# A change to a kernel

A Trainium2 kernel in raw Bass. Each change is traced through the code before it is run; then its result is given, and at the end why.

## The inputs

From the reference program:

~~~python
D_MODEL = 1024
BATCH = 1
SEQ = 1024
DEPTH = 1
DEC_BATCH = 8
DEC_SEQ = 1
PAST_LEN = 8192
PAGE_SIZE = 128
E_CONV = D_MODEL
E_POOL = D_MODEL
CONV_WIDTH = 31
CONV_BUF = CONV_WIDTH - 1
POOL_WINDOWS = (2, 4, 8, 16)
N_POOL_GROUPS = len(POOL_WINDOWS)
POOL_GROUP = E_POOL // N_POOL_GROUPS
POOL_BUF = max(POOL_WINDOWS) - 1
N_BRANCH = 2
D_IN = 3 * E_CONV + 2 * E_POOL + N_BRANCH * D_MODEL
RMS_EPS = 1e-6
LN_EPS = 1e-5
kernel_name = "conv_pool_gated_hybrid_step"
_drawn_inputs = setup_inputs
def setup_inputs(seed: int = 0) -> dict:
    key = jax.random.key(seed)
    ks = jax.random.split(key, 24)
    f32 = jnp.float32
    nrm = lambda k, s, sc: jax.random.normal(k, s, f32) * sc
    return {
        "x_prompt": nrm(ks[0], (BATCH, SEQ, D_MODEL), 1.0),
        "x_sample": nrm(ks[1], (DEC_BATCH, DEC_SEQ, D_MODEL), 1.0),
        "state_conv": nrm(ks[2], (DEPTH, DEC_BATCH, CONV_BUF, E_CONV), 1.0),
        "state_pool": nrm(ks[3], (DEPTH, DEC_BATCH, POOL_BUF, E_POOL), 1.0),
        "c_prompt": nrm(ks[4], (BATCH, D_MODEL), 1.0),
        "c_sample": nrm(ks[5], (DEC_BATCH, D_MODEL), 1.0),
        "w_ada": nrm(ks[6], (DEPTH, D_MODEL, 3 * D_MODEL), 0.5 * D_MODEL ** -0.5),
        "b_ada": nrm(ks[7], (DEPTH, 3 * D_MODEL), 0.01),
        "g_norm": 1.0 + nrm(ks[8], (DEPTH, D_MODEL), 0.02),
        "w_in": nrm(ks[9], (DEPTH, D_MODEL, D_IN), D_MODEL ** -0.5),
        "w_dw": nrm(ks[10], (DEPTH, CONV_WIDTH, E_CONV), CONV_WIDTH ** -0.5),
        "b_dw": nrm(ks[11], (DEPTH, E_CONV), 0.01),
        "ln_g": 1.0 + nrm(ks[12], (DEPTH, E_CONV), 0.02),
        "ln_b": nrm(ks[13], (DEPTH, E_CONV), 0.01),
        "w_a_out": nrm(ks[14], (DEPTH, E_CONV, D_MODEL), E_CONV ** -0.5),
        "w_grp": nrm(ks[15], (DEPTH, N_POOL_GROUPS, POOL_GROUP, POOL_GROUP), POOL_GROUP ** -0.5),
        "pool_scale": 1.0 + nrm(ks[16], (DEPTH, E_POOL), 0.1),
        "w_b_out": nrm(ks[17], (DEPTH, E_POOL, D_MODEL), E_POOL ** -0.5),
        "w_out": nrm(ks[18], (DEPTH, D_MODEL, D_MODEL), D_MODEL ** -0.5),
        "g_final": 1.0 + nrm(ks[19], (D_MODEL,), 0.02),
    }
def setup_inputs(seed=0):
    import zlib
    import numpy as np
    out = dict(_drawn_inputs(seed))
    spreads = {}
    factors = {'b_ada': 4.135,
     'g_norm': 2.839,
     'b_dw': 8.0,
     'ln_g': 8.0,
     'ln_b': 8.0,
     'pool_scale': 5.896,
     'g_final': 2.836}
    for name, (base, spread) in spreads.items():
        noise = np.random.default_rng([zlib.crc32(name.encode()), seed]).standard_normal(out[name].shape)
        drawn = base * np.exp(spread * noise) if base else spread * noise
        out[name] = __import__('jax').numpy.asarray(drawn.astype(out[name].dtype))
    for name, factor in factors.items():
        out[name] = (out[name] * factor).astype(out[name].dtype)
    return out
~~~

## The kernel

This version passes the check below. Parts that the changes do not touch are left out, as marked.

~~~python
from contextlib import ExitStack
import concourse.bass as bass
from concourse import mybir
F32 = mybir.dt.float32
F32R = mybir.dt.float32r
ACT = mybir.ActivationFunctionType
ALU = mybir.AluOpType
AX_X = mybir.AxisListType.X
P = 128
D = 1024
SEQ = 1024
NSAMP = 8
TOK = SEQ + NSAMP
CHUNKS = 3
CW = TOK // CHUNKS
KT = D // P
PAIRS = KT // 2
CONV_W = 31
CONV_BUF = CONV_W - 1
# ... lines 20 to 22 left out
NMOD = 1 + NSAMP
ADA_CHUNK = 512
ADA_BLOCKS = ADA_CHUNK // P
# ... lines 26 to 29 left out
TOKB = CW // TOKBS
# ... lines 31 to 37 left out
FIRST_JOBS = [("merge_a", 0), ("merge_a", 1), ("merge_b", 0), ("merge_b", 1)]
JOB_B = len(FIRST_JOBS)
# ... lines 40 to 42 left out
PAIR_ORDER = [
# ... lines 44 to 49 left out
N = len(PAIR_ORDER)
PAIR_OF = {pair: n for n, pair in enumerate(PAIR_ORDER)}
# ... lines 52 to 55 left out
STORED = {"conv_z": "silu_z", "merge_a": "sig_a", "merge_b": "sig_b"}
STORES = [n for n, (kind, _) in enumerate(PAIR_ORDER) if kind in STORED]
# ... lines 58 to 73 left out
ITEMS = item_table()
LAST = len(ITEMS)
AT = {item: q for q, item in enumerate(ITEMS)}
# ... lines 77 to 80 left out
    for q, (form, n) in enumerate(ITEMS):
# ... lines 82 to 95 left out
        slot = AT["P3", PAIR_OF["pool_in", g]] + 2
# ... lines 97 to 104 left out
POOL_OUT_AT = {(g, x): slot for slot, (g, x, step) in POOL_STEPS.items() if step == "out"}
POOL_HI_AT = {slot + 1: gx for gx, slot in POOL_OUT_AT.items()}
POOL_LO_AT = {slot + 3: gx for gx, slot in POOL_OUT_AT.items()}
# ... lines 108 to 113 stand in the diff
    for slot in range(LAST + 1):
        form, n = ITEMS[slot - 1] if slot else ("", 0)
        kind = PAIR_ORDER[n][0]
        if form in ("P5", "P3") or (kind == "glu_value" and form in ("P2", "P4")) or form == "MIX":
            clock = max(clock, late + slot * SLOT_COST)
            clock += COST["mix" if form == "MIX" else "half"]
            if kind == "glu_value" and form in ("P5", "P3"):
                clock += COST["half"]
        clock += COST["lo"]
        if slot in POOL_STEPS:
# ... lines 124 to 138 stand in the diff
            left[x] -= 1
            clock += cost
            last_x = x
# ... lines 142 to 144 left out
    while left[0] + left[1]:
        x = 1 - last_x if left[1 - last_x] else last_x
        rest.append((g, x))
        left[x] -= 1
        last_x = x
    return taps, rest
TAPS, REST_TAPS = tap_table()
# ... lines 152 to 157 stand in the diff
POOL_EXT_AT = {POOL_OUT_AT[g, 1] + 9: g for g in range(PAIRS)}
B_STORE_AT = {AT["MIX", n] + 9: gx for n, gx in MIX_IN.items()}
WARM_SUMS = 14
# ... lines 161 to 164 left out
WARM_FIRST = 4
WARM_FINAL = 6
SUMS_0_AT = 5
# ... lines 168 to 173 stand in the diff
    return 2 + s + 1 if s < JOB_B else s + 1
def raw_count(s):
    return 16 * (s // 2 + 1) if s < JOB_B else 16 * (s // 2)
def build(nc, t):
    with ExitStack() as ctx:
# ... lines 179 to 187 left out
        hf = at("hf", [2 * KT, TOK], F32, zone_h)
        gr = at("gr", [2 * KT, TOK], F32R, zone_g)
        gf = at("gf", [2 * KT, TOK], F32, zone_g)
        bf = at("bf", [KT, TOK], F32, zone_b)
# ... lines 192 to 203 left out
        conv_y = place("conv_y", [2, TOK], F32)
        conv_u = place("conv_u", [2, CONV_BUF + TOK], F32)
# ... lines 206 to 219 left out
        row_mean = place("row_mean", [TOK], F32)
        stage_lo = place("stage_lo", [2, TOK], F32)
# ... lines 222 to 227 left out
        par_all = place("par_all", [PAIRS, 2, N_PAR], F32)
# ... lines 229 to 236 left out
        mod = place("mod", [6, ADA_BLOCKS, NMOD], F32)
# ... lines 238 to 248 left out
        G_NORM, LN_G, LN_B, G_FINAL = range(4)
# ... lines 250 to 287 left out
        def sem(name):
            return ctx.enter_context(nc.semaphore(name))
# ... lines 290 to 300 left out
        b_loaded = [sem(f"b_loaded{i}") for i in range(3)]
        sigb_loaded = [sem(f"sigb_loaded{i}") for i in range(4)]
        y_loaded = [sem(f"y_loaded{i}") for i in range(4)]
# ... lines 304 to 306 left out
        stage_free = [sem(f"stage_free{i}") for i in range(4)]
        y_free = sem("y_free")
        conv_state_stored = sem("conv_state_stored")
        pool_state_stored = sem("pool_state_stored")
# ... lines 311 to 328 left out
        h_lo_done = sem("h_lo_done")
        h_full_done = sem("h_full_done")
# ... lines 331 to 339 left out
        pe_done = sem("pe_done")
# ... lines 341 to 345 left out
        item_done = sem("item_done")
# ... lines 347 to 349 left out
        c11_out = sem("c11_out")
        c12_out = sem("c12_out")
        c21_out = sem("c21_out")
        c22_out = sem("c22_out")
# ... lines 354 to 359 stand in the diff
        p_ready = sem("p_ready")
        p_hi_done = sem("p_hi_done")
        p_lo_done = sem("p_lo_done")
        y_summed = sem("y_summed")
        b_hi_done = sem("b_hi_done")
        b_lo_done = sem("b_lo_done")
# ... lines 366 to 389 left out
        dve_chain = sem("dve_chain")
        block = ctx.enter_context(nc.Block())
        @block.sync
        def _(sp):
            for n in range(4):
                sp.dma_start(bf[:, 2 * n:2 * n + 2, :], t["x_t"][:, 2 * n:2 * n + 2, :]).then_inc(x_loaded[n], 16)
# ... lines 396 to 404 left out
            sp.dma_start(par_all[:], t["par"]).then_inc(par_loaded, 16)
# ... lines 406 to 415 left out
            def store_y(g):
                for x in range(2):
                    sp.wait_ge(conv_done, 2 * g + x + 1)
                sp.dma_start(t["y_conv"][:, 2 * g:2 * g + 2], conv_y[:]).then_inc(y_free, 16)
            def state_moves(q):
                if q in CONV_STORE_AT:
                    g = CONV_STORE_AT[q]
                    sp.wait_ge(u_ready, 4 * g + 2)
                    sp.dma_start(t["conv_p"][:, 2 * g:2 * g + 2], conv_u[:, :, SEQ:SEQ + CONV_BUF]).then_inc(conv_state_stored, 16)
                    sp.dma_start(t["conv_s"][:, 2 * g:2 * g + 2], ext_conv[:, :, 1:CONV_W, :]).then_inc(conv_state_stored, 16)
# ... lines 426 to 430 left out
                if q in POOL_STORE_AT:
                    g = POOL_STORE_AT[q]
                    sp.wait_ge(u_ready, 4 * g + 4)
                    sp.dma_start(t["pool_p"][:, 2 * g:2 * g + 2], pool_u[:, :, 1 + SEQ:POOL_MAX + SEQ]).then_inc(pool_state_stored, 16)
# ... lines 435 to 440 left out
                if q in B_STORE_AT and B_STORE_AT[q][0] + 1 < PAIRS:
                    g, x = B_STORE_AT[q]
                    sp.wait_ge(mix_out, 2 * g + x + 1)
                    sp.dma_start(t["b"][:, 2 * g + x:2 * g + x + 1], stage_lo[:, x:x + 1, :]).then_inc(stage_free[x], 16)
# ... lines 445 to 447 left out
            for q in range(LAST):
# ... lines 449 to 462 left out
                elif form == "P4":
# ... lines 464 to 467 left out
            for q in range(LAST, LAST + 4):
                sp.wait_ge(item_lo, q - 3)
                s, half = (q - LAST) % 2, (q - LAST) // 2
# ... lines 471 to 500 stand in the diff
            load_main(JOB_B + 5)
            sp.wait_ge(y_sq_summed, KT - 1)
            sp.dma_start(hf[:, 0:KT, :], t["silu_z"]).then_inc(siluz_loaded, 16)
            for s in range(JOB_B + 6, JOB_A + 2):
                load_main(s)
            sp.wait_ge(pe_done, JOB_A)
            sp.dma_start(gf[:, KT:KT + 2, :], t["sig_a"][:, 0:2]).then_inc(siga_loaded[0], 16)
            sp.dma_start(gate_raw[:], t["w_ada"][4]).then_inc(gate_loaded, 16)
            load_main(JOB_A + 2)
            sp.dma_start(gf[:, KT + 2:2 * KT, :], t["sig_a"][:, 2:KT]).then_inc(siga_loaded[1], 16)
# ... lines 511 to 516 left out
            sp.wait_ge(pe_done, JOB_OUT)
            sp.dma_start(hf[:, 0:2, :], t["x_t"][:, 0:2]).then_inc(xres_loaded[0], 16)
            load_main(JOB_OUT + 3)
            sp.dma_start(hf[:, 2:KT, :], t["x_t"][:, 2:KT]).then_inc(xres_loaded[1], 16)
            for s in range(JOB_OUT + 4, JOBS):
                load_main(s)
            for n, (c, m0, m1) in enumerate(OUT_PARTS):
                sp.wait_ge(y_out_ready, n + 1)
                sp.dma_start(t["y"][:, m0:m1, cols(c)], hf[:, KT + m0:KT + m1, cols(c)]).then_inc(out_stored, 16)
            sp.wait_ge(out_stored, 16 * len(OUT_PARTS))
            sp.wait_ge(conv_state_stored, 32 * PAIRS)
            sp.wait_ge(pool_state_stored, 32 * PAIRS)
        @block.gpsimd
        def _(pool):
            nc.gpsimd.memset(c_act[:], 0.0).then_inc(c_padded, 1)
            nc.gpsimd.memset(ones[:], 1.0 / D)
# ... lines 533 to 538 stand in the diff
                    pool.wait_ge(item_done, AT["P1", 2 * c - 8] + 1)
                first = FIRST_PAIR_BLOCK + 4 * c
                tiles0, tiles1 = (t["w_main"][first + x:first + 4:2].rearrange("a p c -> p a c") for x in range(2))
# ... lines 542 to 547 left out
                pool.dma_start(s1, a22, accum_op=ALU.add).then_inc(sum_added, 16)
                pool.dma_start(s3, a11, accum_op=ALU.add).then_inc(sum_added, 16)
# ... lines 550 to 552 left out
                pool.dma_start(s2, a11, accum_op=ALU.add).then_inc(sum_added, 16)
                pool.wait_ge(sum_added, 64 * c + 48)
                pool.dma_start(s4, s2).then_inc(sum_copied, 16)
# ... lines 556 to 561 stand in the diff
                quad = slice(k % QUADS * QUAD, (k % QUADS + 1) * QUAD)
                return nc.tensor.matmul(bank[quad, :], c_act[:, k, :], w[:, k, :], start=(k < QUADS), stop=(k >= KT - QUADS),
                                        tile_position=(0, k % QUADS * QUAD))
            def modulation_turn(bank, rows):
                for j in range(ADA_BLOCKS):
                    last = nc.tensor.matmul(bank[:, j * NMOD:(j + 1) * NMOD], rows[:, j * P:(j + 1) * P], pick[:], start=True, stop=True)
# ... lines 568 to 681 left out
            def t_product(q, bank, form, start=False):
# ... lines 683 to 685 left out
                block_product(q, bank, tr[:, j, 0], tr[:, j, 1], start=start).then_inc(item_done, 1)
            for q in range(LAST):
                form, n = ITEMS[q]
                pe.wait_ge(item_lo, q + 1)
                if form == "P1":
# ... lines 691 to 694 left out
                    else:
                        pe.wait_ge(c21_out, n - 1)
                    if n - 1 in MIX_IN:
                        pe.wait_ge(mix_out, sum(m < n for m in MIX_IN))
                    block_product(q, bank_a(n), hr[:, 0:KH, HALVES[0]], hr[:, KT:KT + KH, HALVES[0]], start=True).then_inc(item_done, 1)
# ... lines 700 to 708 left out
                if form == "P2":
                    pe.wait_ge(seeded, n + 1)
                    block_product(q, bank_b, hr[:, KH:KT, HALVES[0]], hr[:, KT + KH:2 * KT, HALVES[0]]).then_inc(item_done, 1)
# ... lines 712 to 717 left out
                if form == "P3":
                    pe.wait_ge(c22_out, n + 1)
                    block_product(q, bank_c, hr[:, KH:KT, HALVES[1]], hr[:, KT + KH:2 * KT, HALVES[1]]).then_inc(item_done, 1)
                if form == "MIX":
                    g, x = MIX_IN[n]
                    pe.wait_ge(p_lo_done, 2 * g + 2)
                    pe.wait_ge(c21_out, n)
                    pe.wait_ge(c12_out, n)
                    block_product(q, bank_a(n - 1), pool_p[:, 0:2, HALVES[0]], pool_p[:, 2:4, HALVES[0]], n_k=2, start=True)
                    block_product(q, bank_c, pool_p[:, 0:2, HALVES[1]], pool_p[:, 2:4, HALVES[1]], n_k=2, start=True).then_inc(item_done, 1)
            def job(s_par, hi, lo, after_k=None, before_k=None):
                for k in range(KT):
                    if before_k:
                        before_k(k)
                    last = k_step(s_par, k, slice(k * P, (k + 1) * P), hi[k], lo[k], KT)
# ... lines 733 to 740 stand in the diff
                    token_sums(aux[:, 0, 0:CW], row_mean[:, cols(2)], mean_done)
            def var_sums(k):
                if k == 2:
# ... lines 744 to 750 left out
            def job_pairs(first, count, hi, lo):
                for s in range(first, first + count):
                    pe.wait_ge(w_lo_done, lo_count(s))
                    pe.wait_ge(dve_evac, s - 1 - JOB_B)
                    job(s % 2, hi, lo)
            def b_step(s, k):
                return k_step(s % 2, k, slice(k * P, (k + 1) * P), b_hi[k], b_lo[k], KT)
            pe.wait_ge(c11_out, N)
            pe.wait_ge(c21_out, N)
            pe.wait_ge(item_lo, LAST + 2)
            for k in range(KH):
                pe.wait_ge(b_lo_done, k + 1)
                for s in range(JOB_B, JOB_B + 2):
# ... lines 764 to 770 stand in the diff
                for k in range(KH, KT):
                    pe.wait_ge(b_lo_done, k + 1)
                    last = b_step(s, k)
                    if s == JOB_B:
                        mean_third(k)
                last.then_inc(pe_done, 1)
            for s in range(JOB_B + 2, JOB_B + 4):
                pe.wait_ge(w_lo_done, lo_count(s))
                pe.wait_ge(dve_evac, s - 1 - JOB_B)
                job(s % 2, b_hi, b_lo, after_k=var_sums if s == JOB_B + 3 else None)
            job_pairs(JOB_B + 4, 4, b_hi, b_lo)
            a_hi = [br[:, k, :] for k in range(KT)]
            a_lo = [hr[:, k, :] for k in range(KT)]
            def single(s, hi, lo, before_k=None):
                pe.wait_ge(w_lo_done, lo_count(s))
                pe.wait_ge(dve_evac, s - 1 - JOB_B)
# ... lines 787 to 799 left out
            gate_turn(0)
            gate_chunk(1)
            single(JOB_A + 4, a_hi, a_lo)
# ... lines 803 to 809 stand in the diff
            def token_columns(c, rows):
                for b in range(TOKBS):
                    for n, row in enumerate(rows):
                        t0 = c * CW + b * TOKB
                        last = nc.tensor.matmul(aux[0:TOKB, c % 2, b:b + 1], row[:, t0:t0 + TOKB], ones[:, 0:1],
                                                start=(n == 0), stop=(n == len(rows) - 1))
# ... lines 816 to 823 left out
            def last_product(c, s, after_k={}):
                if c == 0:
                    pe.wait_ge(w_lo_done, lo_count(s))
                    pe.wait_ge(dve_evac, s - 1 - JOB_B)
# ... lines 828 to 831 left out
                last.then_inc(pe_done, 1)
# ... lines 833 to 852 left out
        def _(act):
            def split_hi(slot, n, loaded):
                act.wait_ge(raw_full[slot], loaded)
                nc.scalar.activation(w_hi[:, slot, 0:n], w_raw[:, slot, 0:n], ACT.Copy).then_inc(w_hi_done, 1)
# ... lines 857 to 863 left out
            def ada_out(q):
# ... lines 865 to 867 left out
                nc.scalar.activation(ada_rows[:, q % 2, :], ada_bank[q], ACT.Copy).then_inc(ada_rows_ready, 1)
            def h_hi(e):
                q, j = e // 2, e % 2
                act.wait_ge(h_scaled, e + 1)
                nc.scalar.activation(hr[:, e, 0:SEQ], bf[:, e, 0:SEQ], ACT.Identity, bias=mod[:, q, j, 0:1]).then_inc(h_hi_done, 1)
# ... lines 873 to 878 stand in the diff
                nc.scalar.activation(w_hi[:, s, n], w_raw[:, s, n], ACT.Copy).then_inc(w_hi_done, 1)
            for e in range(KT):
                act.wait_ge(x_loaded[e // 2], 16)
                nc.scalar.activation(hf[:, e, :], bf[:, e, :], ACT.Square).then_inc(x_squared, 1)
            first_split(0, 0)
            act.wait_ge(x_var_done, 1)
            nc.scalar.activation(x_rstd, x_sums, ACT.Sqrt, bias=eps[:, 0:1]).then_inc(x_std_ready, 1)
# ... lines 886 to 889 left out
            for g in range(2):
                act.wait_ge(x_spread, g + 1)
                nc.scalar.activation(row_rstd[:, g * QCOLS:(g + 1) * QCOLS], rstd_bank[g], ACT.Copy).then_inc(rstd_copied, 1)
            ada_out(0)
            for e in range(KT):
                h_hi(e)
                if e % 2 == 1 and e // 2 + 1 < 4:
                    ada_out(e // 2 + 1)
# ... lines 898 to 906 stand in the diff
            def store_first(s):
                kind, x = FIRST_JOBS[s]
                act.wait_ge(act_evac, s + 1)
                act.dma_start(t[STORED[kind]][:, x:x + 1], stage[s].rearrange("p (a t) -> p a t", a=1)).then_inc(stage_free[s], 16)
            def item_split(q):
                n = item_columns(q)
                if q < 2:
                    act.wait_ge(pe_done, 3)
                elif q < 6:
                    act.wait_ge(pe_done, 4)
                elif q < LAST:
                    act.wait_ge(item_done, q - 3)
                else:
                    act.wait_ge(item_done, AT["MIX", max(MIX_IN)] + 1)
# ... lines 921 to 928 stand in the diff
                nc.scalar.activation(tr[:, T_OF[form], 0], tf[:, T_OF[form], 1], ACT.Copy).then_inc(t_hi_done, 1)
            evac_first(2)
# ... lines 931 to 937 left out
            FUNC = {"glu_gate": ACT.Sigmoid, "merge_a": ACT.Sigmoid, "merge_b": ACT.Sigmoid, "pool_z": ACT.Silu, "conv_z": ACT.Silu,
                    "pool_in": ACT.Copy}
            def row_free(n, x):
# ... lines 941 to 943 left out
                if kind == "pool_z":
                    act.wait_ge(stage_free[x], 16 * (1 + g))
                if kind in STORED:
                    act.wait_ge(stage_free[2 + x], 16 * (1 + STORES.index(n)))
# ... lines 948 to 955 left out
            def store_tile(n, x):
                kind, g = PAIR_ORDER[n]
                act.wait_ge(act_out, ACT_OUT["C12" if x == 0 else "C21", n])
                act.dma_start(t[STORED[kind]][:, 2 * g + x:2 * g + x + 1], stage_hi[:, x:x + 1, :]).then_inc(stage_free[2 + x], 16)
# ... lines 960 to 969 stand in the diff
                act.wait_ge(item_done, slot)
                if form == "P1":
                    if n:
                        act.wait_ge(c11_out, n)
                    nc.scalar.activation(bank_b, bank_a(n), ACT.Copy).then_inc(seeded, 1)
                if form == "P6":
                    if n:
                        act.wait_ge(c12_out, n)
                    nc.scalar.activation(halves(u2[:]), bank_a(n), ACT.Copy).then_inc(u2_ready, 1)
                if form == "P7":
                    if n:
                        act.wait_ge(c22_out, n)
                    nc.scalar.activation(halves(u3[:]), bank_a(n), ACT.Copy).then_inc(u3_ready, 1)
                if form == "P2" and kind != "glu_value":
# ... lines 984 to 986 left out
                    act.sem_inc(c11_out, 1)
                if form == "P4" and kind != "glu_value":
                    row_free(n, 1)
                    nc.scalar.activation(halves(row_of(n, 1)[:, HALVES[0]]), bank_a(n), FUNC[kind], scale=-1.0).then_inc(act_out, 1)
                    act.wait_ge(act_out, ACT_OUT["C21", n])
                    act.sem_inc(c21_out, 1)
                before, n_before = ITEMS[slot - 2] if slot > 1 else ("", 0)
                if PAIR_ORDER[n_before][0] not in ("glu_value", "pool_in"):
                    if before == "P5":
                        c22_function(n_before)
                    if before == "P3":
                        c12_function(n_before)
                if 3 <= slot and slot + 3 < LAST + 4:
                    item_split(slot + 3)
                if before == "P3" and PAIR_ORDER[n_before][0] in STORED:
                    store_tile(n_before, 0)
                if form == "P4" and kind in STORED:
                    store_tile(n, 1)
                if slot in POOL_HI_AT:
# ... lines 1006 to 1013 stand in the diff
            for e in range(2, KT):
                b_split_hi(e)
            def split_for(s):
                if s + 2 < JOBS:
                    act.wait_ge(pe_done, s + 1)
                    split_hi(s % 2, KT * P, raw_count(s + 2))
            for c in range(CHUNKS):
# ... lines 1021 to 1031 stand in the diff
                nc.scalar.activation(row_rstd[:, cols(c)], aux[:, c % 2, 0:CW], ACT.Sqrt, bias=eps[:, 1:2]).then_inc(y_std_ready, 1)
            def silu_y(e):
                act.wait_ge(y_normed, e + 1)
                nc.scalar.activation(bf[:, e, :], bf[:, e, :], ACT.Silu, bias=vecs[:, LN_B, e:e + 1],
                                     scale=vecs[:, LN_G, e:e + 1]).then_inc(y_silu, 1)
            silu_y(0)
            silu_y(1)
            split_for(JOB_B + 3)
            for e in range(KT):
                act.wait_ge(a_full, e + 1)
                nc.scalar.activation(br[:, e, :], full_a, ACT.Copy).then_inc(a_hi_done, 1)
# ... lines 1043 to 1047 left out
            for m in range(KT):
                if m in (3, 4):
                    n = m - 3
                    act.wait_ge(gate_done, n + 1)
                    nc.scalar.activation(gate_rows[:], aux[:, n, :], ACT.Copy).then_inc(gate_rows_ready, 1)
                split_for(JOB_A + m)
                act.wait_ge(m_full, m + 1)
                nc.scalar.activation(gr[:, m, :], hf[:, KT + m, :], ACT.Copy).then_inc(m_hi_done, 1)
            def final_square(n, m, t0, t1):
                row = hf[:, KT + m, t0:t1]
                act.wait_ge(x_new_ready, n + 1)
                nc.scalar.activation(bf[:, m, t0:t1], row, ACT.Square).then_inc(x_new_squared, 1)
                act.wait_ge(x_new_squared, n + 1)
                nc.scalar.activation(row, row, ACT.Copy, scale=vecs[:, G_FINAL, m:m + 1]).then_inc(x_new_scaled, 1)
# ... lines 1062 to 1064 left out
            for c in range(CHUNKS):
# ... lines 1066 to 1068 left out
                if c == 0:
                    nc.scalar.activation(row_rstd[:, cols(c)], aux[:, 0, 0:CW], ACT.Sqrt, bias=eps[:, 0:1]).then_inc(f_std_ready, 1)
                else:
                    nc.scalar.activation(tok_rstd[0:TOKB, c * TOKBS:(c + 1) * TOKBS], aux[0:TOKB, c % 2, 0:TOKBS], ACT.Sqrt,
                                         bias=eps[0:TOKB, 0:1]).then_inc(f_std_ready, 1)
        @block.vector
        def _(dve):
            v = nc.vector
            links = [0]
            def link(ins):
                links[0] += 1
                ins.then_inc(dve_chain, 1)
                dve.wait_ge(dve_chain, links[0])
            def split_lo(slot, n, count):
                dve.wait_ge(w_hi_done, count)
                v.tensor_tensor(w_lo[:, slot, 0:n], w_raw[:, slot, 0:n], w_hi[:, slot, 0:n].bitcast(F32), ALU.subtract).then_inc(w_lo_done, 1)
# ... lines 1085 to 1178 left out
            def results(slot):
# ... lines 1180 to 1208 left out
                if form == "P2" and kind == "glu_value":
# ... lines 1210 to 1212 left out
                    v.tensor_tensor(halves(row_of(n, 0)[:, first]), bank_b, halves(sig[:, 0, first]), ALU.mult).then_inc(c11_out, 1)
                if form == "P4" and kind == "glu_value":
                    dve.wait_ge(item_done, slot)
                    dve.wait_ge(act_out, ACT_OUT["C21", n - 1])
                    v.scalar_tensor_tensor(out=halves(row_of(n, 1)[:, first]), in0=bank_a(n), scalar=-1.0, in1=halves(sig[:, 1, first]),
                                           op0=ALU.mult, op1=ALU.mult).then_inc(c21_out, 1)
                if form == "MIX":
                    g, x = MIX_IN[n]
                    z = PAIR_OF["pool_z", g]
                    dve.wait_ge(item_done, slot)
# ... lines 1223 to 1229 left out
                    dve.sem_inc(mix_out, 1)
            def pool_step(g, x, step):
# ... lines 1232 to 1242 left out
                full = sig[:, x, :]
# ... lines 1244 to 1251 left out
                v.tensor_tensor(full[:, 0:POOL_MAX], full[:, 0:POOL_MAX], u[:, POOL_MAX:2 * POOL_MAX], ALU.subtract)
                v.tensor_tensor(full[:, SEQ:TOK], full[:, SEQ:TOK], u[:, POOL_MAX + SEQ:POOL_MAX + TOK], ALU.subtract).then_inc(p_ready, 1)
            def pool_lo(g, x):
                dve.wait_ge(p_hi_done, g * 2 + (x + 1))
                v.tensor_tensor(pool_p[:, 2 + x, :], sig[:, x, :], pool_p[:, x, :].bitcast(F32), ALU.subtract).then_inc(p_lo_done, 1)
            tap_no = [0, 0]
            tap_link = [0, 0]
            def conv_samples(g, x):
                ys = conv_y[:, x, SEQ:TOK]
                link(v.tensor_tensor(prod[:], ext_conv[:, x, :, :], wide(par_all[:, g, x, 0:CONV_W], NSAMP), ALU.mult))
                link(v.tensor_reduce(ys, prod[:].rearrange("p k s -> p s k"), AX_X, ALU.add))
# ... lines 1263 to 1292 stand in the diff
                if slot:
                    results(slot)
                item_lo_part(slot + 2)
# ... lines 1296 to 1299 left out
                for g, x in TAPS[slot]:
                    tap(g, x)
                if slot >= LAST - 1:
# ... lines 1303 to 1310 left out
            def split_for(s):
                if s + 2 < JOBS:
                    split_lo(s % 2, KT * P, lo_count(s + 2))
            def merge_b(m):
                s = JOB_B + m
                dve.wait_ge(pe_done, s + 1)
                dve.wait_ge(sigb_loaded[m // 2], 16)
                row = hf[:, KT + m, :]
                v.tensor_tensor(by_chunk(row), ps_job(s), by_chunk(row), ALU.mult).then_inc(dve_evac, 1)
            dve.wait_ge(mean_ready, CHUNKS)
# ... lines 1321 to 1336 stand in the diff
                dve.wait_ge(y_std_ready, c + 1)
                link(v.reciprocal(row_rstd[:, cols(c)], row_rstd[:, cols(c)]))
            for e in range(KT):
                if e == 3:
                    merge_b(3)
                    split_for(JOB_B + 3)
                last = v.tensor_tensor(bf[:, e, :], bf[:, e, :], row_rstd, ALU.mult)
# ... lines 1344 to 1346 left out
            for e in range(KT):
                dve.wait_ge(y_silu, e + 1)
                v.tensor_tensor(full_a, bf[:, e, :], hf[:, e, :], ALU.mult).then_inc(a_full, 1)
# ... lines 1350 to 1354 left out
                dve.sem_inc(a_lo_done, 1)
            merge_b(7)
            split_for(JOB_B + 7)
            for m in range(KT):
                s = JOB_A + m
                dve.wait_ge(pe_done, s + 1)
                dve.wait_ge(siga_loaded[min(m // 2, 1)], 16)
                t_row, m_row = gf[:, KT + m, :], hf[:, KT + m, :]
                v.tensor_tensor(by_chunk(t_row), ps_job(s), by_chunk(t_row), ALU.mult).then_inc(dve_evac, 1)
                dve.wait_ge(dve_evac, s + 1 - JOB_B)
                v.tensor_tensor(m_row, t_row, m_row, ALU.add).then_inc(m_full, 1)
                split_for(s)
                dve.wait_ge(m_hi_done, m + 1)
                v.tensor_tensor(gr[:, KT + m, :], m_row, gr[:, m, :].bitcast(F32), ALU.subtract).then_inc(m_lo_done, 1)
                if m in (4, 5):
                    n = m - 4
                    dve.wait_ge(gate_turned, n + 1)
                    v.tensor_tensor(mod[:, 4 + n, :, :], aux[:, n, 0:ADA_BLOCKS * NMOD].rearrange("p (j n) -> p j n", j=ADA_BLOCKS),
                                    wide(ada_b[:, 4 + n, :], NMOD), ALU.add).then_inc(gate_ready, 1)
# ... lines 1374 to 1385 left out
            for m in range(KT - 2):
                dve.wait_ge(pe_done, JOB_OUT + m + 1)
# ... lines 1388 to 1399 left out
            def last_sum(c, tiles):
                for m in tiles:
                    dve.wait_ge(x_new_squared, 2 * c + m + 1)
                    ins = v.tensor_tensor(sq_sum[:, cols(c)], sq_sum[:, cols(c)], bf[:, m, cols(c)], ALU.add)
# ... lines 1404 to 1411 left out
            def norm(rstd):
                c, m0, m1 = next(parts)
                dve.wait_ge(x_new_scaled, KT + 2 * c)
                rows = hf[:, KT + m0:KT + m1, cols(c)]
# ... lines 1416 to 1438 left out
def kernel(**inputs):
# ... lines 1440 to 1493 left out
    def rows(x):
# ... lines 1495 to 1499 left out
~~~

## The check

Each version is built for the chip and then run in the instruction-level simulator with its race detector on. The run must end, and the outputs must be finite and agree with the reference within bounds. A version can fail by a data race, a semaphore race, a deadlock, NaN or inf, wrong values, a read of memory that it has not written, or a refusal by the build. The simulator fills memory that was never written with NaN and refuses most reads of bytes that still belong to an earlier tile.

## Change 1, to the kernel above

~~~diff
--- before.py
+++ after.py
@@ -108,6 +108,7 @@
 SLOT_COST = 2745
 LAG = 1500
 COST = {"lo": 580, "half": 680, "tap": 1165, "first_tap": 1900, "last_tap": 2270, "level": 1130, "out": 2100, "pool_lo": 1150, "mix": 1370}
+GV_AT = {form: [AT[form, PAIR_OF["glu_value", g]] for g in range(PAIRS)] for form in ("P3", "P4")}
 def tap_table():
     taps = {slot: [] for slot in range(LAST + 1)}
     clock, late, left, g, last_x = 0, 0, {0: 0, 1: 0}, -1, 1
@@ -124,15 +125,15 @@
             clock += COST["out" if POOL_STEPS[slot][2] == "out" else "level"]
         if slot in POOL_LO_AT:
             clock += COST["pool_lo"]
-        if (form, kind) == ("P3", "glu_value"):
+        if slot - 2 in GV_AT["P3"]:
             g += 1
-            left[0] = CONV_W
-        if (form, kind) == ("P4", "glu_value"):
-            left[1] = CONV_W
+            left[0] = CONV_W - 1
+        if slot - 2 in GV_AT["P4"]:
+            left[1] = CONV_W - 1
         due = g + 1 < PAIRS and slot == AT["P5", PAIR_OF["glu_value", g + 1]]
         while left[0] + left[1]:
             x = 1 - last_x if left[1 - last_x] else last_x
-            cost = COST["first_tap" if left[x] == CONV_W else "last_tap" if left[x] == 1 else "tap"]
+            cost = COST["first_tap" if left[x] == CONV_W - 1 else "last_tap" if left[x] == 1 and g == PAIRS - 1 else "tap"]
             if not due and clock + cost > late + (slot + 1) * SLOT_COST + LAG:
                 break
             taps[slot].append((g, x))
@@ -152,6 +153,8 @@
 Y_STORE_AT = {max(slot for slot in TAPS if (g, 0) in TAPS[slot] or (g, 1) in TAPS[slot]) + 7: g for g in range(PAIRS - 1)}
 def later(form, kind, slots):
     return {AT[form, PAIR_OF[kind, g]] + slots: g for g in range(PAIRS)}
+MEAN_AFTER = {9: 0, 12: 1}
+TAP0_AT = {AT[form, PAIR_OF["glu_value", g]] + 2: (g, x) for g in range(PAIRS) for x, form in enumerate(("P3", "P4"))}
 CONV_STORE_AT = later("P3", "glu_value", 9)
 CONV_EXT_AT = later("P4", "glu_value", 14)
 POOL_STORE_AT = later("P3", "pool_in", 10)
@@ -168,6 +171,8 @@
 SUMS_1_AT = 6
 SPREAD_AT = 3
 OUT_PARTS = [(0, 0, 4), (0, 4, KT), (1, 0, 4), (1, 4, KT), (2, 0, 2), (2, 2, 4), (2, 4, 6), (2, 6, KT)]
+B_HI = [0, 1, 2, 3, 8, 9, 10, 11]
+B_LO = [4, 5, 6, 7, 12, 13, 14, 15]
 N_PAR = CONV_W + 2
 N_POOLC = DOUBLINGS + 1 + 2 * POOL_MAX
 def lo_count(s):
@@ -354,6 +359,8 @@
         act_out = sem("act_out")
         mix_out = sem("mix_out")
         samples_done = sem("samples_done")
+        tap0_done = sem("tap0_done")
+        mean_added = sem("mean_added")
         dve_evac = sem("dve_evac")
         u_ready = sem("u_ready")
         conv_done = sem("conv_done")
@@ -471,30 +478,34 @@
                 sp.dma_start(raw4[:, q % 4, :], t["w_main"][MAIN_B + s][:, (lower, upper)[half]]).then_inc(raw_loaded[q % 4], 16)
             for x in range(2):
                 sp.wait_ge(stage_free[x], 16 * PAIRS)
-            sp.wait_ge(item_done, AT["P5", N - 1] + 1)
-            sp.dma_start(gf[:, KT:KT + 2, :], t["b"][:, 0:2]).then_inc(b_loaded[0], 16)
-            sp.dma_start(gf[:, KT + 2:KT + 4, :], t["b"][:, 2:4]).then_inc(b_loaded[1], 16)
+            sp.wait_ge(item_done, AT["P7", N - 1] + 1)
+            sp.dma_start(gf[:, B_LO[0]:B_LO[1] + 1, :], t["b"][:, 0:2]).then_inc(b_loaded[0], 16)
+            sp.dma_start(gf[:, B_LO[2]:B_LO[3] + 1, :], t["b"][:, 2:4]).then_inc(b_loaded[1], 16)
             sp.wait_ge(item_done, AT["P4", N - 1] + 1)
-            sp.dma_start(gf[:, KT + 4:KT + 6, :], t["b"][:, 4:6]).then_inc(b_loaded[2], 16)
+            sp.dma_start(gf[:, B_LO[4]:B_LO[5] + 1, :], t["b"][:, 4:6]).then_inc(b_loaded[2], 16)
             def load_main(s):
                 if s < JOB_B + 4:
                     sp.wait_ge(item_lo, LAST + 4)
                 else:
                     sp.wait_ge(w_lo_done, lo_count(s - 2))
                 sp.dma_start(w_raw[:, s % 2, :], t["w_main"][MAIN_B + s - JOB_B]).then_inc(raw_full[s % 2], 16)
+            sp.wait_ge(item_done, LAST)
             load_main(JOB_B + 2)
             load_main(JOB_B + 3)
+            for k in range(2, 4):
+                sp.wait_ge(stage_free[k], 16 * (1 + len(STORES)))
+            sp.dma_start(hf[:, KT:KT + 2, :], t["sig_b"][:, 0:2]).then_inc(sigb_loaded[0], 16)
             store_y(PAIRS - 1)
             sp.wait_ge(c12_out, N)
+            sp.wait_ge(y_summed, 2)
             sp.wait_ge(conv_state_stored, 32 * PAIRS)
             sp.wait_ge(pool_state_stored, 32 * PAIRS)
-            sp.wait_ge(y_free, 16 * PAIRS)
             for n in range(4):
-                sp.dma_start(bf[:, 2 * n:2 * n + 2, :], t["y_conv"][:, 2 * n:2 * n + 2]).then_inc(y_loaded[n], 16)
-            sp.wait_ge(item_done, LAST)
-            for k in range(2, 4):
-                sp.wait_ge(stage_free[k], 16 * (1 + len(STORES)))
-            for n in range(4):
+                if n == 3:
+                    sp.wait_ge(y_free, 16 * PAIRS)
+                rows = slice(2 * n, 2 * n + 2)
+                sp.dma_start(bf[:, rows, :], t["y_conv"][:, rows]).then_inc(y_loaded[n], 16)
+            for n in range(1, 4):
                 rows = slice(2 * n, 2 * n + 2)
                 sp.dma_start(hf[:, KT + 2 * n:KT + 2 * n + 2, :], t["sig_b"][:, rows]).then_inc(sigb_loaded[n], 16)
             load_main(JOB_B + 4)
@@ -533,6 +544,12 @@
             nc.gpsimd.memset(eps[:, 0:1], RMS_EPS)
             nc.gpsimd.memset(row_mean[:], 0.0)
             nc.gpsimd.memset(eps[:, 1:2], LN_EPS).then_inc(ones_ready, 1)
+            def add_rows(g):
+                pool.wait_ge(y_free, 16 * (g + 1))
+                for x in range(2):
+                    if g or x:
+                        pool.wait_ge(mean_added, 32 * g + 16 * x)
+                    pool.dma_start(row_mean[:], t["y_conv"][:, 2 * g + x, :], accum_op=ALU.add).then_inc(mean_added, 16)
             pool.wait_ge(ada_loaded[3][1], 16)
             for c in range(N // 2):
                 if c >= 4:
@@ -556,6 +573,9 @@
                 pool.wait_ge(sum_copied, 64 * c + 64)
                 pool.dma_start(s4, a12, accum_op=ALU.add).then_inc(sum_added, 16)
                 pool.wait_ge(sum_added, 64 * c + 64)
+                if c in MEAN_AFTER:
+                    add_rows(MEAN_AFTER[c])
+            add_rows(PAIRS - 2)
         @block.tensor
         def _(pe):
             def modulation_product(bank, k, w):
@@ -733,8 +753,8 @@
                     if after_k:
                         after_k(k)
                 last.then_inc(pe_done, 1)
-            b_hi = [gr[:, k, :] for k in range(KT)]
-            b_lo = [gr[:, KT + k, :] for k in range(KT)]
+            b_hi = [gr[:, k, :] for k in B_HI]
+            b_lo = [gr[:, k, :] for k in B_LO]
             def mean_third(k):
                 if k == KH:
                     pe.wait_ge(mean_ready, 1)
@@ -764,7 +784,7 @@
                     b_step(s, k)
             pe.wait_ge(item_lo, LAST + 4)
             pe.wait_ge(c12_out, N)
-            pe.wait_ge(y_summed, 2 * PAIRS)
+            pe.wait_ge(y_summed, 2)
             for c in range(2):
                 token_sums(aux[:, c, 0:CW], row_mean[:, cols(c)], mean_done)
             for s in range(JOB_B, JOB_B + 2):
@@ -803,7 +823,7 @@
             gate_turn(1)
             single(JOB_A + 5, a_hi, a_lo)
             job_pairs(JOB_A + 6, 2, a_hi, a_lo)
-            m_hi, m_lo = b_hi, b_lo
+            m_hi, m_lo = [gr[:, k, :] for k in range(KT)], [gr[:, KT + k, :] for k in range(KT)]
             single(JOB_OUT, m_hi, m_lo, before_k=lambda k: pe.wait_ge(m_lo_done, k + 1))
             job_pairs(JOB_OUT + 1, 4, m_hi, m_lo)
             single(JOB_OUT + 5, m_hi, m_lo)
@@ -873,6 +893,9 @@
                 if j == 0:
                     act.wait_ge(h_samples_ready, q + 1)
                     nc.scalar.activation(hr[:, e:e + 2, SEQ:TOK], bf[:, e:e + 2, SEQ:TOK], ACT.Copy).then_inc(h_samples_hi, 1)
+            def h_full(e):
+                act.wait_ge(h_lo_done, e + 1)
+                nc.scalar.activation(bf[:, e, 0:SEQ], bf[:, e, 0:SEQ], ACT.Identity, bias=mod[:, e // 2, e % 2, 0:1]).then_inc(h_full_done, 1)
             def first_split(s, half):
                 n = slice(half * KT * P // 2, (half + 1) * KT * P // 2)
                 act.wait_ge((raw_full if half else first_half_loaded)[s], 16)
@@ -898,9 +921,11 @@
                 if e == 1:
                     first_split(0, 1)
                     first_split(1, 1)
-            for e in range(KT):
-                act.wait_ge(h_lo_done, e + 1)
-                nc.scalar.activation(bf[:, e, 0:SEQ], bf[:, e, 0:SEQ], ACT.Identity, bias=mod[:, e // 2, e % 2, 0:1]).then_inc(h_full_done, 1)
+                if e % 2 == 1 and e > 1:
+                    h_full(e - 3)
+                    h_full(e - 2)
+            h_full(KT - 2)
+            h_full(KT - 1)
             def evac_first(s):
                 act.wait_ge(pe_done, s + 1)
                 nc.scalar.activation(by_chunk(stage[s]), ps_job(s), ACT.Sigmoid).then_inc(act_evac, 1)
@@ -921,8 +946,9 @@
                 act.wait_ge(raw_loaded[q % 4], 16 * (q // 4 + 1))
                 nc.scalar.activation(ring(q)[0][:, 0:n], raw4[:, q % 4, 0:n], ACT.Copy).then_inc(item_hi, 1)
             for s in range(2):
+                act.wait_ge(pe_done, s + 1)
+                split_hi(s, KT * P, raw_count(s + 2))
                 evac_first(s)
-                split_hi(s, KT * P, raw_count(s + 2))
                 store_first(s)
             for form in ("P6", "P7", "P5", "P4"):
                 act.wait_ge(t_summed, 3 if form == "P6" else 4)
@@ -960,10 +986,10 @@
             def b_split_hi(e):
                 if e < 6:
                     act.wait_ge(b_loaded[e // 2], 16)
-                    nc.scalar.activation(gr[:, e, :], gf[:, KT + e, :], ACT.Copy).then_inc(b_hi_done, 1)
+                    nc.scalar.activation(gr[:, B_HI[e], :], gf[:, B_LO[e], :], ACT.Copy).then_inc(b_hi_done, 1)
                 else:
                     act.wait_ge(mix_out, 2 * PAIRS)
-                    nc.scalar.activation(gr[:, e, :], stage_lo[:, e - 6, :], ACT.Copy).then_inc(b_hi_done, 1)
+                    nc.scalar.activation(gr[:, B_HI[e], :], stage_lo[:, e - 6, :], ACT.Copy).then_inc(b_hi_done, 1)
             for slot in range(1, LAST + 1):
                 form, n = ITEMS[slot - 1]
                 kind = PAIR_ORDER[n][0]
@@ -1006,8 +1032,17 @@
                     g, x = POOL_HI_AT[slot]
                     act.wait_ge(p_ready, 2 * g + x + 1)
                     nc.scalar.activation(pool_p[:, x, :], sig[:, x, :], ACT.Copy).then_inc(p_hi_done, 1)
+                if slot in TAP0_AT:
+                    g, x = TAP0_AT[slot]
+                    act.wait_ge(u_ready, 4 * g + 2)
+                    act.wait_ge(c11_out if x == 0 else c21_out, PAIR_OF["glu_value", g] + 1)
+                    if g:
+                        act.wait_ge(y_free, 16 * g)
+                    nc.scalar.activation(conv_y[:, x, 0:SEQ], conv_u[:, x, 0:SEQ], ACT.Identity, bias=par_all[:, g, x, CONV_W:CONV_W + 1],
+                                         scale=par_all[:, g, x, 0:1]).then_inc(tap0_done, 1)
+                if slot == LAST - 2:
+                    b_split_hi(0)
                 if slot == LAST - 1:
-                    b_split_hi(0)
                     b_split_hi(1)
             c12_function(N - 1)
             store_tile(N - 1, 0)
@@ -1021,11 +1056,12 @@
                 act.wait_ge(mean_done, c + 1)
                 nc.scalar.activation(row_mean[:, cols(c)], aux[:, c % 2, 0:CW], ACT.Copy).then_inc(mean_ready, 1)
             for e in range(KT):
-                if e == 4:
+                if e == 2:
                     split_for(JOB_B)
+                if e == 5:
+                    split_for(JOB_B + 1)
                 act.wait_ge(y_centred, e + 1)
                 nc.scalar.activation(hf[:, e, :], bf[:, e, :], ACT.Square).then_inc(y_squared, 1)
-            split_for(JOB_B + 1)
             split_for(JOB_B + 2)
             for c in range(CHUNKS):
                 act.wait_ge(y_var_done, c + 1)
@@ -1263,30 +1299,33 @@
                 link(v.tensor_scalar(ys, ys, par_all[:, g, x, CONV_W:CONV_W + 1], None, ALU.add))
                 dve.sem_inc(samples_done, 1)
             def tap(g, x):
-                k = tap_no[x] % CONV_W
+                k = 1 + tap_no[x] % (CONV_W - 1)
                 y = conv_y[:, x, 0:SEQ]
-                if k == 0:
+                if k == 1:
+                    dve.wait_ge(tap0_done, 2 * g + x + 1)
                     if g:
                         dve.wait_ge(y_free, 16 * g)
                     conv_samples(g, x)
-                    ins = v.tensor_scalar(y, conv_u[:, x, 0:SEQ], par_all[:, g, x, 0:1], par_all[:, g, x, CONV_W:CONV_W + 1], ALU.mult, ALU.add)
                 else:
                     dve.wait_ge(dve_chain, tap_link[x])
-                    ins = v.scalar_tensor_tensor(out=y, in0=conv_u[:, x, k:k + SEQ], scalar=par_all[:, g, x, k:k + 1], in1=y,
-                                                 op0=ALU.mult, op1=ALU.add)
+                ins = v.scalar_tensor_tensor(out=y, in0=conv_u[:, x, k:k + SEQ], scalar=par_all[:, g, x, k:k + 1], in1=y,
+                                             op0=ALU.mult, op1=ALU.add)
                 ins.then_inc(dve_chain, 1)
                 links[0] += 1
                 tap_link[x] = links[0]
                 tap_no[x] += 1
                 if k == CONV_W - 1:
                     dve.wait_ge(dve_chain, tap_link[x])
-                    link(v.tensor_tensor(row_mean[:], row_mean[:], conv_y[:, x, :], ALU.add))
-                    dve.sem_inc(y_summed, 1)
                     dve.sem_inc(conv_done, 1)
+                    if g == PAIRS - 1:
+                        if x == 0:
+                            dve.wait_ge(mean_added, 32 * (PAIRS - 1))
+                        link(v.tensor_tensor(row_mean[:], row_mean[:], conv_y[:, x, :], ALU.add))
+                        dve.sem_inc(y_summed, 1)
             def b_split_lo(e):
                 dve.wait_ge(b_hi_done, e + 1)
-                full = gf[:, KT + e, :] if e < 6 else stage_lo[:, e - 6, :]
-                v.tensor_tensor(gr[:, KT + e, :], full, gr[:, e, :].bitcast(F32), ALU.subtract).then_inc(b_lo_done, 1)
+                full = gf[:, B_LO[e], :] if e < 6 else stage_lo[:, e - 6, :]
+                v.tensor_tensor(gr[:, B_LO[e], :], full, gr[:, B_HI[e], :].bitcast(F32), ALU.subtract).then_inc(b_lo_done, 1)
             item_lo_part(0)
             item_lo_part(1)
             for slot in range(LAST + 1):
@@ -1321,16 +1360,16 @@
             for e in range(KT):
                 dve.wait_ge(y_loaded[e // 2], 16)
                 v.tensor_tensor(bf[:, e, :], bf[:, e, :], row_mean[:], ALU.subtract).then_inc(y_centred, 1)
-                if e == 5:
+                if e == 1:
                     merge_b(0)
                     split_for(JOB_B)
+                if e == 5:
+                    merge_b(1)
+                    split_for(JOB_B + 1)
             for e in range(1, KT):
                 dve.wait_ge(y_squared, e + 1)
                 v.tensor_tensor(sq_sum, hf[:, 0, :] if e == 1 else sq_sum, hf[:, e, :], ALU.add).then_inc(y_sq_summed, 1)
                 dve.wait_ge(y_sq_summed, e)
-                if e == 4:
-                    merge_b(1)
-                    split_for(JOB_B + 1)
             merge_b(2)
             split_for(JOB_B + 2)
             for c in range(CHUNKS):
~~~

### Trace

1. Hunks in order.
 - `GV_AT`, `tap_table`: 30 DVE taps per row, one slot later.
 - `MEAN_AFTER`, `TAP0_AT`: schedules.
 - `B_HI`, `B_LO`: rows of `gr`/`gf`.
 - Semaphores `tap0_done` and `mean_added` are added.
 - SP tail: `gf` loads wait for P7, `sig_b` rows 0:2 move up, and the `bf` loads wait for `y_summed` 2, with `y_free` only before n=3.
 - Pool: `add_rows` accumulates `y_conv` into `row_mean`.
 - PE: b row lists, `y_summed` 2, explicit `m_hi`/`m_lo`.
 - ACT: `h_full` is interleaved, `split_hi` precedes `evac_first`, tap 0 is added, `b_split_hi(0)` comes one slot earlier, and splits move.
 - DVE: `tap`, `b_split_lo` and the `merge_b` positions change.

2. Tap counts. `left[x] = CONV_W - 1` is 30, and `k = 1 + tap_no[x] % 30` runs 1..30. Trip 0 gives k=1, trip 15 gives 16, trip 29 gives 30, and trip 30 restarts at 1. Tap 0 comes from ACT with `scale=par_all[..., 0:1]` and the bias, so all 31 taps and one bias remain. `k == CONV_W - 1` still marks the last tap.

3. Does tap 0 read finished data? For x=0 it waits `u_ready` 4g+2 and `c11_out` n+1; for x=1, `c21_out` n+1. The SP state store relies on the same `u_ready` 4g+2 for both tails of `conv_u`. The DVE writes the first halves with `.then_inc(c11_out, 1)` and `.then_inc(c21_out, 1)`. Both halves of each row are covered. The lines that increment `u_ready` are left out.

4. Does tap 0 overwrite a row being stored? For g=1 it waits `y_free` 16, for g=3 it waits 48. The next store cannot be issued before `conv_done` of the next pair, so each value belongs to one DMA set. DVE waits `tap0_done` 2g+x+1 before k=1: 1, 2 for g=0 and 7, 8 for g=3. ACT issues x=0 before x=1. The next rewrite of `conv_u` follows DVE taps that have seen `tap0_done`. Samples in `conv_y[SEQ:]` do not overlap ACT's write.

5. Can ACT block on `y_free` for ever? Taps of g-1 are forced out by DVE slot A = AT["P5", glu_value g], and the store comes at SP q no later than A+7. SP there needs about `item_lo` A+4, which DVE makes in slot A+1 from a high part ACT makes in slot A. The P3 of the pair follows its P5, so ACT reaches the wait at A+3 or later. The circle does not close. The other waits that ACT needs from DVE are met in `results(slot)` and `pool_step`, which precede the taps of that slot.

6. `par_all` is now read on ACT. Its `par_loaded` wait is in left-out lines. DVE used the same table, and ACT follows DVE through `u_ready`; nothing printed shows a missing order.

7. `row_mean`. Pool memsets it, with `ones_ready` on a later memset. The first accumulate comes after c=9, past waits on `item_done`, whose PE products come after PE's wait for `ones_ready`. `mean_added` waits are none, 16, 32, 48, 64, 80, so accumulates never overlap. The DMA page of the Trainium skill says that an accumulate reads and later writes its destination, so this chain is what is needed. Accumulation from GpSimd is allowed there too. Each source row waits `y_free` 16, 32 or 48. DVE adds pair 3 after `mean_added` 96 = 6·16; x=0 starts and ends first, and `link` orders x=1.

8. Does the Pool wait starve later sums? After c=9 it waits for pair 0's store, while c=10 serves pairs 20 and 21. Conv pair 0 ends by the P5 of glu_value 1. `PAIR_ORDER` is left out, but three more conv pairs must follow. c=12 is the final group, so the other two waits hold nothing back.

9. b rows. `tr` has four forms of four rows each if it fills the 16 rows of `gr`; the old code loaded rows 8..11 after P5 and 12, 13 after P4, which fits forms P6, P7, P5, P4 at 0, 4, 8, 12. New `B_LO` 4..7 after P7 and 12, 13 after P4 agree. `B_HI` 0 at slot LAST-2 lands in P6's region, finished earlier. `B_HI[4]` = 8 is written after the loop. Low parts for e < 6 overwrite the same row they were read from, as one elementwise pass. PE uses the same lists, and `m_hi`/`m_lo` return to 0..7 and 8..15.

10. SP `bf` loads. Rows 0..5 read `y_conv` pairs 0..2; `y_summed` 2 implies `mean_added` 96, hence `y_free` 48. Rows 6, 7 wait for 64. Does `conv_y` itself share memory with `bf` rows 0..5? Its last store may still read then. The placement lines 192 to 203 are left out, so this stays open. The added `y_summed` wait covers DVE's late read of `conv_y`.

11. `sig_b` rows 0, 1 go to `hf[KT:KT+2]` after `item_done` LAST, when no item product reads `hr`, and after `stage_free` says they are stored. `merge_b(0)` and `merge_b(1)` both need only `sigb_loaded[0]`.

12. Tail interleave. DVE centres e=0, 1, then needs `pe_done` and ACT's split; ACT splits at e=2 before waiting `y_centred` 3. DVE centres through e=5, then needs the second split; ACT makes it at e=5 before waiting `y_centred` 6. `w_raw` for JOB_B+2 and +3 is loaded ahead. What PE's JOB_B waits for, `b_lo_done`, `y_summed` and `mean_ready` 1 included, comes before the first centring. No circle.

13. `h_full`. At e=3 ACT waits `h_lo_done` 2, with `ada_out(2)` already issued; at e=5 it waits for 4, with `ada_out(3)` issued. Each `h_full(e)` follows `h_hi(e)` and the low part. DVE's order here is left out; a low part for pair 0 delayed past every scale would hang, but nothing printed suggests it.

14. `split_hi` before `evac_first` carries its own `pe_done` s+1, so slot s of `w_hi` is free, and the evacuation order is unchanged.

15. No fault follows from the printed lines. The riskiest new access is the `bf` load ahead of the final `y_free`; its DRAM side is closed by `y_summed` 2 through `mean_added` 96 and by the n=3 wait, its SBUF side rests on unseen placement. The forecast is a pass, with a data race there as the main alternative.

Verdict before the run: it passes the check (chance of passing: 68 in 100).

### Result

The version passed the check. It also gave the right result on a Trainium2 chip.

## Why change 1 passed

A near version failed with a data race:

~~~text
RaceCondition: Single-core race (core 0)
WRITE(bf_53) without proper synchronization with prior op READ(conv_y_58) which is DVE instruction #701, but this WRITE is only synchronized with DVE instructions through #700. The current op is SDMA packets on HWDGE queue of SP (qSPDynamicHW) engines 0,1,2,3,4,5,6,7,8,9,10,11,12,13,14,15 (#254 on engine 0).
Prior Instruction I-11471 : DVE TensorTensor out=[dt.float32@row_mean_70_set:[[1032, 128], [1, 1032]]] in=[dt.float32@row_mean_70_set:[[1032, 128], [1, 1032]], dt.float32@conv_y_58_set+1032:[[2064, 128], [1, 1032]]] op=AluOpType.add  update:S[dve_chain]++1
[cut]
~~~

From that version to this one:

~~~diff
--- before.py
+++ after.py
@@ -498,4 +498,5 @@
             store_y(PAIRS - 1)
             sp.wait_ge(c12_out, N)
+            sp.wait_ge(y_summed, 2)
             sp.wait_ge(conv_state_stored, 32 * PAIRS)
             sp.wait_ge(pool_state_stored, 32 * PAIRS)
~~~

The fragile place is the reload of `bf` after the last conv pair. The near version's message reports a `bf` write racing with a `conv_y` read, so the two share SBUF bytes. Before the change, `tap` ran `link(v.tensor_tensor(row_mean[:], row_mean[:], conv_y[:, x, :], ALU.add))` before `dve.sem_inc(conv_done, 1)`, and `link` waits for the add. `store_y` waits `conv_done`, so that wait also covered the add's read.

The change raises `conv_done` first and adds afterwards. `conv_done` and `y_free` then say nothing about the last add, that of row x=1. The near version's message shows this: the write is ordered with DVE only through #700, while #701 is the add with input `conv_y_58_set+1032`, row x=1. The differing line, `sp.wait_ge(y_summed, 2)`, waits for both linked adds before any `bf` load.

The store of pair 3 also reads `conv_y`. Its `y_free` wait now stands only before n == 3. That wait orders nothing for the loads of rows 0 to 5; which `bf` rows lie over `conv_y` is not printed. The passing run reported no race there.

The deciding rule comes from the code and the message: a DMA may overwrite bytes that another engine's compute reads only after a wait that covers the last such read.

The trace in hindsight. The forecast was right. Step 10 decided it: it asked whether `conv_y` shares memory with `bf` and noted that the added `y_summed` wait covers DVE's late read. It did not say that `conv_done` had covered that read before the change. Recounted: six accumulates give `mean_added` 96, `y_summed` ends at 2, and rows 6 and 7 wait for `y_free` 64. Step 9's form layout and the orders in steps 3, 6 and 13 rested on left-out lines. The near version's message settles that the buffers overlap. The pass settles for the simulator that the pair 3 store does not race with the loads of rows 0 to 5.

To carry over. When a change moves a semaphore increment ahead of a later read of the same buffer, list every writer that relied on that semaphore, aliased buffers included, and check that each now waits for the later read.
